# A change to a kernel

A Trainium2 kernel in raw Bass. Each change is traced through the code before it is run; then its result is given, and at the end why.

## The inputs

From the reference program:

~~~python
D_MODEL = 1024
BATCH = 1
SEQ = 1024
DEPTH = 1
CHUNK = 64
Q_BLOCK = 128
DIFF_HEADS = 4
DIFF_DH = 64
DIFF_QK_W = DIFF_HEADS * 2 * DIFF_DH
DIFF_V_W = DIFF_HEADS * 2 * DIFF_DH
GLA_HEADS = 4
GLA_DK = 64
GLA_DV = 128
GLA_QK_W = GLA_HEADS * GLA_DK
GLA_V_W = GLA_HEADS * GLA_DV
GLA_RANK = 16
GLA_GATE_NORM = 16.0
IN_WIDTHS = (DIFF_QK_W, DIFF_QK_W, DIFF_V_W,
             GLA_QK_W, GLA_QK_W, GLA_V_W, GLA_V_W, GLA_RANK,
             D_MODEL, D_MODEL)
IN_WIDTH = sum(IN_WIDTHS)
N_EXPERTS = 32
TOP_K = 4
D_FF = D_MODEL
SWIGLU_LIMIT = 7.0
SWIGLU_ALPHA = 1.702
MOE_BLOCK = 128
N_MOD = 6
EPS = 1e-6
kernel_name = 'hybrid_diffattn_gla_moe_block'
_drawn_inputs = setup_inputs
def setup_inputs(seed: int = 0) -> dict:
    key = jax.random.key(seed)
    ks = jax.random.split(key, 26)
    f32 = jnp.float32
    L, D, E, F = DEPTH, D_MODEL, N_EXPERTS, D_FF
    def nrm(k, shape, scale):
        return jax.random.normal(k, shape, f32) * scale
    return {
        'x': nrm(ks[0], (BATCH, SEQ, D), 1.0),
        'c': nrm(ks[1], (BATCH, D), 1.0),
        'w_ada': nrm(ks[2], (L, D, N_MOD * D), D ** -0.5),
        'b_ada': nrm(ks[3], (L, N_MOD * D), 0.02),
        'norm1_g': 1.0 + nrm(ks[4], (L, D), 0.1),
        'w_in': nrm(ks[5], (L, D, IN_WIDTH), D ** -0.5),
        'lambda_q1': nrm(ks[6], (L, DIFF_DH), 0.1),
        'lambda_k1': nrm(ks[7], (L, DIFF_DH), 0.1),
        'lambda_q2': nrm(ks[8], (L, DIFF_DH), 0.1),
        'lambda_k2': nrm(ks[9], (L, DIFF_DH), 0.1),
        'diff_norm_g': 1.0 + nrm(ks[10], (L, 2 * DIFF_DH), 0.1),
        'w_alpha_up': nrm(ks[11], (L, GLA_RANK, GLA_QK_W), GLA_RANK ** -0.5),
        'b_alpha': nrm(ks[12], (L, GLA_QK_W), 0.1),
        'gla_norm_g': 1.0 + nrm(ks[13], (L, GLA_DV), 0.1),
        'w_branch_diff': nrm(ks[14], (L, DIFF_V_W, D), DIFF_V_W ** -0.5),
        'w_branch_gla': nrm(ks[15], (L, GLA_V_W, D), GLA_V_W ** -0.5),
        'w_out': nrm(ks[16], (L, D, D), D ** -0.5),
        'norm2_g': 1.0 + nrm(ks[17], (L, D), 0.1),
        'w_router': nrm(ks[18], (L, D, E), D ** -0.5),
        'b_router': nrm(ks[19], (L, E), 0.01),
        'w_gate_up': nrm(ks[20], (L, E, D, 2 * F), D ** -0.5),
        'b_gate_up': nrm(ks[21], (L, E, 2 * F), 0.01),
        'w_down': nrm(ks[22], (L, E, F, D), F ** -0.5),
        'b_down': nrm(ks[23], (L, E, D), 0.01),
        'final_norm_g': 1.0 + nrm(ks[24], (D,), 0.1),
    }
def setup_inputs(seed=0):
    import zlib
    import numpy as np
    out = dict(_drawn_inputs(seed))
    spreads = {}
    factors = {'lambda_q1': 125.968,
     'lambda_k2': 142.472,
     'b_gate_up': 8.0,
     'b_down': 8.0,
     'lambda_k1': 5.047}
    for name, (base, spread) in spreads.items():
        noise = np.random.default_rng([zlib.crc32(name.encode()), seed]).standard_normal(out[name].shape)
        drawn = base * np.exp(spread * noise) if base else spread * noise
        out[name] = jnp.asarray(drawn.astype(out[name].dtype))
    for name, factor in factors.items():
        out[name] = (out[name] * factor).astype(out[name].dtype)
    return out
~~~

## The kernel

This version passes the check below. Parts that the changes do not touch are left out, as marked.

~~~python
import math
from contextlib import ExitStack
import concourse.bass as bass
from concourse import mybir
F32 = mybir.dt.float32
F32R = mybir.dt.float32r
I32 = mybir.dt.int32
U32 = mybir.dt.uint32
ALU = mybir.AluOpType
ACT = mybir.ActivationFunctionType
AX = mybir.AxisListType.X
P = 128
D = 1024
SEQ = 1024
KT = D // P
NT = SEQ // P
# ... lines 17 to 21 left out
NE = 32
TOPK = 4
FF = 1024
EPS = 1e-6
LIMIT = 7.0
# ... lines 27 to 29 left out
N = 512
SLOTS = 2
# ... lines 32 to 36 left out
CH = 4
FC = FF // CH
FIRST_K = 6
TURN_A_K = 5
GATE_MAX = LIMIT / (1.0 + math.exp(-ALPHA * LIMIT))
PASSED = []
def wait_apart(eng, sem, value):
    eng.wait_ge(sem, value)
    eng.sem_inc(PASSED[0], 1)
class Count:
    def __init__(self, eng, sem, base=0):
        self.eng, self.sem, self.base, self.n = eng, sem, base, 0
    def inc(self, ins):
        self.n += 1
        return ins.then_inc(self.sem, 1)
# ... lines 52 to 58 left out
def three(pe, out, a, w, first, last):
    pe.matmul(out, a[0], w[0], start=first, stop=False)
    pe.matmul(out, a[0], w[1], start=False, stop=False)
    return pe.matmul(out, a[1], w[0], start=False, stop=last)
def phase_modulate(nc, m):
    sem, sb = m.sem, m.scoped
# ... lines 65 to 72 left out
        cols = sb(ctx, "small_columns", [P, SMALL], F32)
        csig = sb(ctx, "csig", [P, KT], F32)
        more = sb(ctx, "wada_more", [P, 2, 2, N], F32)
# ... lines 76 to 81 left out
        one = sb(ctx, "one_column", [P, 1], F32)
        pt = m.psum(ctx, "pt0", [P, TURNED, SEQ])
        pv = m.psum(ctx, "pv0", [P, 2, N])
        ps = pv[:, 1, P:P + SMALL]
# ... lines 86 to 94 left out
        summed = sem("m_summed")
# ... lines 96 to 101 left out
        kept = sem("m_kept")
# ... lines 103 to 287 left out
    sem, sb = m.sem, m.scoped
    with ExitStack() as ctx:
        raw = m.win_raw
# ... lines 291 to 296 left out
        ps = m.psum(ctx, "ps1", [P, 4, N])
# ... lines 298 to 305 left out
        stored = [sem(f"p_stored{i}") for i in range(4)]
# ... lines 307 to 355 left out
            def piece(q, k):
                if k == 0 and q:
                    act.wait_ge(raw_in[q % 2], 16 * ((q + 1) // 2))
                act.activation(wH[:, q % 2, k], raw[:, q % 2, k], ACT.Copy).then_inc(hi, 1)
# ... lines 360 to 378 left out
            def piece(q, k):
                dve.wait_ge(hi, q * KT + k + 1)
                dve.tensor_tensor(wL[:, q % 2, k], raw[:, q % 2, k], wH[:, q % 2, k].bitcast(F32), ALU.subtract).then_inc(lo, 1)
# ... lines 382 to 444 left out
    sem, sb = m.sem, m.scoped
    G = 4
    with ExitStack() as ctx:
        raw = sb(ctx, "wg_raw", [P, KT, P], F32)
# ... lines 449 to 453 left out
        bias = sb(ctx, "a_bias", [P, 2, SEQ], F32)
# ... lines 455 to 460 left out
        at = sb(ctx, "a_at", [P, SEQ], F32)
        aT = sb(ctx, "a_aT", [P, SEQ], F32)
        sq = sb(ctx, "a_sq", [P, DV], F32)
        kept = sb(ctx, "a_kept", [P, 2 * NT, DV], F32)
# ... lines 465 to 474 left out
        on = at[:].rearrange("p (b j n) -> p b j n", b=2, j=G)
# ... lines 476 to 479 left out
        once_in = sem("a_once_in")
# ... lines 481 to 492 left out
        turned = sem("a_turned")
# ... lines 494 to 501 left out
        hi = sem("a_hi")
        lo = sem("a_lo")
# ... lines 504 to 513 left out
        U = 2 * NT
# ... lines 515 to 843 left out
    sem, sb = m.sem, m.scoped
# ... lines 845 to 869 left out
        kept = sb(ctx, "g_kept", [P, NT, HEADS, DV], F32)
        on = sb(ctx, "g_on", [P, 2, HEADS, DV], F32)
# ... lines 872 to 877 left out
        once_in = sem("g_once_in")
# ... lines 879 to 899 left out
        gated = sem("g_gated")
        summed = sem("g_summed")
# ... lines 902 to 1153 left out
    sem, sb = m.sem, m.scoped
    with ExitStack() as ctx:
        raw = m.wb_raw
# ... lines 1157 to 1161 left out
        ps = m.psum(ctx, "ps3", [P, 2, 2, N])
# ... lines 1163 to 1168 left out
        summed = sem("b_summed")
# ... lines 1170 to 1258 left out
def routing_tiles(m, ctx, name, rank_ps=None):
    r, sb, sem = Memory(), m.scoped, m.sem
# ... lines 1261 to 1268 left out
    r.at = sb(ctx, name + "_at", [P, TOPK, NE], F32)
# ... lines 1270 to 1272 left out
    r.ps = m.psum(ctx, name + "_ps", [P, 4, P])
# ... lines 1274 to 1304 left out
        ins = dve.tensor_tensor(m.so_far[:, t], m.so_far[:, t - 1], r.mask[:, b], ALU.add)
    else:
        ins = dve.tensor_copy(m.so_far[:, t], r.mask[:, b])
# ... lines 1308 to 1317 left out
        ins = dve.scalar_tensor_tensor(out=r.wc[:, b], in0=r.hot[:, b, k], scalar=w[:, k:k + 1], in1=r.wc[:, b], op0=ALU.mult, op1=ALU.add)
# ... lines 1319 to 1360 left out
def phase_out(nc, m):
    sem, sb = m.sem, m.scoped
    with ExitStack() as ctx:
        more = sb(ctx, "wo_raw", [P, 4 - OUT_AHEAD, D], F32)
        raw = [m.wo_ahead[:, k] if k < OUT_AHEAD else more[:, k - OUT_AHEAD] for k in range(4)]
# ... lines 1366 to 1368 left out
        x2 = sb(ctx, "o_x2", [P, 2, D], F32)
# ... lines 1370 to 1375 left out
        ps = m.psum(ctx, "ps4", [P, 2, D])
# ... lines 1377 to 1382 left out
        zeros = zero[:].unsqueeze(1).to_broadcast([P, 4, D // 4])
# ... lines 1384 to 1388 left out
        zero_out = sem("o_zero_out")
        once_in = sem("o_once_in")
# ... lines 1391 to 1406 left out
        stored = [sem(f"o_stored{i}") for i in range(2)]
        block = ctx.enter_context(nc.Block())
        @block.sync
        def _(sp):
# ... lines 1411 to 1419 left out
            sp.dma_start(wr[:], m.w_router[0].rearrange("(k p) n -> p k n", p=P)).then_inc(once_in, 16)
            sp.dma_start(br[:], m.b_router.to_broadcast([P, NE])).then_inc(once_in, 16)
            for t in range(NT):
# ... lines 1423 to 1438 stand in the diff
                act.wait_ge(raw_in[k % 4], 16 * (k // 4 + 1))
                act.activation(wH[:, k], raw[k % 4], ACT.Copy).then_inc(whi, 1)
# ... lines 1441 to 1556 left out
def phase_route(nc, m):
    sem, sb = m.sem, m.scoped
    ROWS = MAX_ROUNDS + 2
    with ExitStack() as ctx:
# ... lines 1561 to 1570 left out
        row = sb(ctx, "r_row", [1, 4, ROWS], F32)
        row2 = sb(ctx, "r_row2", [1, 8, ROWS], F32)
        braw = sb(ctx, "r_braw", [P, FF], F32)
        pq = sb(ctx, "r_pq", [P, 1], F32)
        pqi = sb(ctx, "r_pqi", [P, 2], I32)
        pc = m.psum(ctx, "pc5", [P, N])
# ... lines 1577 to 1582 stand in the diff
        cummed = sem("r_cummed")
        rows_in = sem("r_rows_in")
        rows_out = sem("r_rows_out")
# ... lines 1586 to 1592 stand in the diff
        def _(sp):
            for j in range(4):
                sp.dma_start(braw[j * NE:(j + 1) * NE], m.b_gate_up[0, :, (j // 2) * FF:(j // 2 + 1) * FF]).then_inc(bias_raw, 16)
            for c in range(2):
                for half in range(2):
# ... lines 1598 to 1606 stand in the diff
            c.step(pool.iota(ridi[:], [[1, ROWS]], base=0, channel_multiplier=0))
# ... lines 1608 to 1627 left out
        def _(pe):
# ... lines 1629 to 1635 left out
                ins = pe.matmul(ptab[0:1, j * ROWS:(j + 1) * ROWS], m.ones[0:NE, 0:1], rv[:, j], start=True, stop=True)
# ... lines 1637 to 1642 stand in the diff
# ... lines 1643 to 1682 left out
            for j in range(4):
                v.inc(dve.tensor_copy(m.table[:, :, j], row2[:, j]))
# ... lines 1685 to 1690 stand in the diff
                v.inc(dve.tensor_tensor(low, braw[j * NE:(j + 1) * NE], low.bitcast(F32), ALU.subtract))
# ... lines 1692 to 1696 left out
def load_gu(m, sp, e, c, b, half, done):
    w = m.w_gate_up[0].rearrange("e (k p) (g n) -> e p k g n", p=P, g=2)
    k = slice(half * (KT // 2), (half + 1) * (KT // 2))
    for g in range(2):
        src = w[bass.ds(e, 1), :, k, g, c * FC:(c + 1) * FC].rearrange("a p k n -> p (a k) n")
        sp.dma_start(m.gu_raw[:, b, k, g], src).then_inc(done, 16)
def load_dn(m, sp, e, c, b, done):
# ... lines 1704 to 1728 stand in the diff
        ys = sb(ctx, "e_y", [P, D], F32)
        warm = sb(ctx, "e_warm", [P, 1], F32)
        dest = sb(ctx, "e_dest", [P, 2, SLOTS, 2], I32)
        p_gu = m.psum(ctx, "e_pgu", [P, 2, 2, FC])
        p_dn = m.psum(ctx, "e_pdn", [P, SLOTS, D])
# ... lines 1734 to 1747 stand in the diff
        pick_used = sem("e_pick_used")
        activated = sem("e_activated")
        a_turned = sem("e_a_turned")
        a_hi_done = sem("e_a_hi_done")
        a_lo_done = sem("e_a_lo_done")
        dn_done = sem("e_dn_done")
        x_hi_done = sem("e_x_hi_done")
        x_lo_done = sem("e_x_lo_done")
        x1_hi_done = sem("e_x1_hi_done")
        x1_lo_done = sem("e_x1_lo_done")
        x_turned = sem("e_x_turned")
        xT_done = sem("e_xT_done")
        dest_kept = sem("e_dest_kept")
        y_out = sem("e_y_out")
        once_in = sem("e_once_in")
        scattered = m.scattered
# ... lines 1764 to 1766 left out
        def expert_of(eng, r):
            return entry(eng, r, 0, NE - 1)
        def rounds(eng, body):
            n = eng.value_load(m.rounds[0:1, 0:1], min_val=1, max_val=MAX_ROUNDS)
            with eng.Fori(0, n) as r:
                U = eng.snap(entry(eng, r, 3, 4 * (MAX_ROUNDS * SLOTS)))
                two = entry(eng, r, 2, 1)
                with eng.If(two > 0):
                    body(r, U, True)
                with eng.Else():
                    body(r, U, False)
            return eng.snap(entry(eng, n - 1, 3, 4 * (MAX_ROUNDS * SLOTS)) + 4 + 4 * entry(eng, n - 1, 2, 1)), n
        def units(two):
            slots = (1, 0) if two else (0,)
# ... lines 1781 to 1788 stand in the diff
                    body()
            else:
                body()
        @block.sync
        def _(sp):
            def gu(e, c, b, half):
# ... lines 1795 to 1804 stand in the diff
            def body(r, U, two, final=False):
                here = expert_of(sp, r)
# ... lines 1807 to 1815 stand in the diff
                            gu(here if c == 0 else there, (c + 3) % CH, (c + 1) % 2, half)
                        else:
                            sp.sem_inc(gu_in[(c + 1) % 2][half], 32)
                    wait_apart(sp, dn_lo_done, KD * q4 + KD * (c + 1))
                    if c < 2 or not final:
# ... lines 1821 to 1829 stand in the diff
                U = sp.snap(entry(sp, r, 3, 4 * (MAX_ROUNDS * SLOTS)))
                two = entry(sp, r, 2, 1)
# ... lines 1832 to 1835 left out
            U = sp.snap(entry(sp, end, 3, 4 * (MAX_ROUNDS * SLOTS)))
            two = entry(sp, end, 2, 1)
            with sp.If(two > 0):
                body(end, U, True, True)
            with sp.Else():
                body(end, U, False, True)
# ... lines 1842 to 1855 stand in the diff
                at = entry(pool, r, 1, NE * LIST - GROUP)
                pool.dma_start(rows[:], m.lists[bass.ds(at, GROUP), :].rearrange("(s p) c -> p s c", p=P)).then_inc(rows_in, 16)
# ... lines 1858 to 1894 left out
        def _(pe):
# ... lines 1896 to 1908 left out
            def turn_a(n):
                pe.wait_ge(activated, n + 2)
                pe.wait_ge(a_lo_done, n + 1)
# ... lines 1912 to 1918 stand in the diff
                    pe.wait_ge(y_out, blocks)
# ... lines 1920 to 1927 stand in the diff
                if half == 0:
                    pe.wait_ge(gathered[s], 16)
                for k in range(4):
                    kk = 4 * half + k
                    ins = pe.transpose(p_dn[:, s, kk * P:(kk + 1) * P], xg[:, s, kk * P:(kk + 1) * P], m.ident[:])
                ins.then_inc(x_turned, 1)
# ... lines 1934 to 1971 stand in the diff
# ... lines 1972 to 1975 left out
            def dn_piece(r, c, j):
# ... lines 1977 to 1979 left out
                act.activation(dn_hi[:, b, j], dn_raw[:, b, j], ACT.Copy).then_inc(dn_hi_done, 1)
            def stage_x(r, i):
# ... lines 1982 to 2006 stand in the diff
            act.activation(warm[:], m.eps[:], ACT.Gelu_apprx_sigmoid)
            for s in (1, 0):
                for half in range(2):
                    act.wait_ge(x_turned, 2 * (1 - s) + half + 1)
                    act.activation(xT[:, s, 4 * half:4 * half + 4].rearrange("p k n -> p (k n)"), p_dn[:, s, half * N:(half + 1) * N], ACT.Copy).then_inc(xT_done, 1)
                if s:
                    high_x1(0)
# ... lines 2014 to 2025 stand in the diff
                        todo = [("g", 1), ("g", 2), ("g", 3)]
                    if s == 1 or not two:
                        act.wait_ge(hidden, n + 2)
                    def piece():
                        if todo:
# ... lines 2031 to 2065 stand in the diff
                b = c % 2
                dve.wait_ge(gu_hi_done, count + 1)
                dve.tensor_tensor(gu_lo[:, b, 2 * j:2 * j + 2], gu_raw[:, b, 2 * j:2 * j + 2].rearrange("p k g n -> p k (g n)"),
                                  gu_hi[:, b, 2 * j:2 * j + 2].bitcast(F32), ALU.subtract).then_inc(gu_lo_done, 1)
            def dn_piece(count, c, j):
# ... lines 2071 to 2111 stand in the diff
            choose(0)
            for j in range(QG):
                gu_piece(j, 0, j)
            low_x1(0)
# ... lines 2116 to 2126 stand in the diff
                        todo = [("g", 1), ("g", 2), ("g", 3)]
                    def piece():
                        if todo:
                            kind, j = todo.pop(0)
                            if kind == "d":
# ... lines 2132 to 2168 stand in the diff
        nrm = sb(ctx, "c_nrm", [P, NT, 4], F32)
# ... lines 2170 to 2175 stand in the diff
        rooted = sem("c_rooted")
        rstd = sem("c_rstd")
        done = sem("c_done")
# ... lines 2179 to 2181 left out
        def _(sp):
            for t in range(NT):
                b = t % 2
# ... lines 2185 to 2196 stand in the diff
                ins.then_inc(biased, 1)
        @block.vector
        def _(dve):
            def scale(t):
# ... lines 2201 to 2203 left out
                dve.wait_ge(rstd, t + 1)
# ... lines 2205 to 2218 stand in the diff
        @block.scalar
# ... lines 2220 to 2230 left out
def build(nc, x, c, w_ada, b_ada, norm1_g, w_in, lambda_q1, lambda_k1, lambda_q2, lambda_k2, diff_norm_g, w_alpha_up, b_alpha,
          gla_norm_g, w_branch_diff, w_branch_gla, w_out, norm2_g, w_router, b_router, w_gate_up, b_gate_up, w_down, b_down,
          final_norm_g, out):
    with ExitStack() as ctx:
# ... lines 2235 to 2241 left out
        def dram(name, shape, dt=F32):
            return nc.dram_tensor(name, shape, dt, kind="Internal").ap()
        m.by_token = dram("proj_by_token", [4, SEQ, N])
# ... lines 2245 to 2254 stand in the diff
            phase_sems.append(nc.alloc_semaphore(name))
            return phase_sems[-1]
# ... lines 2257 to 2260 left out
        m.sem = sem
        m.scoped = lambda c, name, shape, dt: c.enter_context(nc.sbuf_tensor(name, shape, dt))
        m.psum = lambda c, name, shape: c.enter_context(nc.psum_tensor(name, shape, F32))
        sb = lambda name, shape, dt: m.scoped(ctx, name, shape, dt)
        m.gate2 = sb("gate2", [P, D], F32)
        m.ident = sb("ident", [P, P], F32)
        m.eps = sb("eps", [P, 1], F32)
        m.cols = sb("norm_cols", [P, 2], F32)
        m.csil = sb("silu_c", [P, KT], F32)
        m.wcT = sb("weights_transposed", [NE, NT, P], F32)
        m.table = sb("rounds", [1, MAX_ROUNDS + 2, 4], I32)
        m.rounds = sb("round_count", [1, 2], I32)
        vectors = ExitStack()
        m.mod = m.scoped(vectors, "mod", [P, 3 * D], F32)
        with ExitStack() as merged:
            with ExitStack() as scope:
                with ExitStack() as normed:
# ... lines 2278 to 2285 left out
                    scope.enter_context(nc.sbuf_tensor("right_pad", [P, 24], F32, side="right"))
# ... lines 2287 to 2293 left out
                m.wb_raw = ahead.enter_context(nc.sbuf_tensor("wb_raw", [P, 2, 2, HEADS, P], F32, side="right"))
# ... lines 2295 to 2303 left out
            def right(name, shape, dt):
                return routing.enter_context(nc.sbuf_tensor(name, shape, dt, side="right"))
# ... lines 2306 to 2313 left out
        vectors.close()
# ... lines 2315 to 2321 stand in the diff
            m.xg = m.scoped(raw, "e_xg", [P, SLOTS, D], F32)
            m.rows = m.scoped(raw, "e_rows", [P, SLOTS, LIST_WORDS], I32)
            kept = [nc.alloc_semaphore(f"e_kept{i}") for i in range(10)]
# ... lines 2325 to 2330 left out
            phase_sems.extend(kept)
# ... lines 2332 to 2337 stand in the diff
_INS = ["x", "c", "w_ada", "b_ada", "norm1_g", "w_in", "lambda_q1", "lambda_k1", "lambda_q2", "lambda_k2", "diff_norm_g",
# ... lines 2339 to 2355 left out
~~~

## The check

Each version is built for the chip and then run in the instruction-level simulator with its race detector on. The run must end, and the outputs must be finite and agree with the reference within bounds. A version can fail by a data race, a semaphore race, a deadlock, NaN or inf, wrong values, a read of memory that it has not written, or a refusal by the build. The simulator fills memory that was never written with NaN and refuses most reads of bytes that still belong to an earlier tile. The race detector takes semaphore waits and drains, with what follows from them, as order. Queue order serves between TensorE's matmuls and transposes, except in the row-tile case below; on another engine it does not order a compute instruction's write after an earlier compute instruction's read, whatever the distance. It also counts as data races, when nothing orders them, two engines on one PSUM bank and 32-partition quadrant, reads included; two matmuls from different row tiles of one tiling mode into one bank and quadrant; and two Pool instructions in which different Q7 cores both read or both write the same 16 partitions, the cores being counted from each operand's start partition. A wait on an engine's compute instruction covers its earlier compute instructions. Most reads of SBUF or PSUM bytes last written under another tensor's name are refused, padding included.

## Change 1, to the kernel above

~~~diff
--- before.py
+++ after.py
@@ -1423,16 +1423,18 @@
                 rows = slice(t * P, (t + 1) * P)
                 if t == 0:
                     sp.wait_ge(zeroed, 1)
+                sp.dma_start(m.y_sum[rows, :].rearrange("p (a n) -> p a n", a=4), zeros).then_inc(zero_out, 16)
+                if t == 0:
                     sp.dma_start(m.y_sum[SEQ:SEQ + P, :].rearrange("p (a n) -> p a n", a=4), zeros).then_inc(zero_out, 16)
                 sp.wait_ge(added, t + 1)
-                sp.dma_start(m.y_sum[rows, :], x2[:, t % 2]).then_inc(stored[t % 2], 16)
+                sp.dma_start(m.x2[rows, :], x2[:, t % 2]).then_inc(stored[t % 2], 16)
                 if t + 2 < NT:
                     sp.dma_start(xt[:, t % 2], m.x[0, (t + 2) * P:(t + 3) * P, :]).then_inc(x_in[t % 2], 16)
                 sp.wait_ge(h2_done, t + 1)
                 sp.dma_start(m.h2[rows, :], h2[:, t % 2]).then_inc(stored[t % 2], 16)
             for b in range(2):
                 sp.wait_ge(stored[b], 32 * (NT // 2))
-            sp.wait_ge(zero_out, 16)
+            sp.wait_ge(zero_out, 16 * (NT + 1))
         @block.scalar
         def _(act):
             for k in range(KT):
@@ -1577,6 +1579,7 @@
         pw = m.psum(ctx, "pw5", [P, N])
         ptab = m.psum(ctx, "pt5", [P, N])
         pe_of = m.psum(ctx, "pe5", [P, N])
+        pb = m.psum(ctx, "pb5", [P, 2, 2 * KT, NE])
         pool_set = sem("r_pool_set")
         filled = sem("r_filled")
         cum_in = sem("r_cum_in")
@@ -1586,7 +1589,7 @@
         xg_set = sem("r_xg_set")
         bias_raw = sem("r_bias_raw")
         bias_up = sem("r_bias_up")
-        bias_kept = sem("r_bias_kept")
+        bias_turned = sem("r_bias_turned")
         bias_hi = sem("r_bias_hi")
         block = ctx.enter_context(nc.Block())
         @block.sync
@@ -1598,9 +1601,6 @@
                     load_gu(m, sp, 0, c, c, half, m.gu_in[c][half])
                 load_dn(m, sp, 0, c, c, m.dn_in[c])
             sp.wait_ge(bias_up, 1)
-            for j in range(2):
-                sp.dma_start(m.hidden_bias[:, j * FF:(j + 1) * FF], braw[2 * j * NE:(2 * j + 1) * NE]).then_inc(bias_kept, 16)
-            sp.wait_ge(bias_kept, 32)
         @block.gpsimd
         def _(pool):
             c = Count(pool, pool_set)
@@ -1637,6 +1637,11 @@
             pe.matmul(pe_of[:, 0:ROWS], m.ones[0:NE, :], rv[:, 0], start=True, stop=True)
             pe.matmul(ptab[0:1, 4 * ROWS:4 * ROWS + 1], m.ones[0:NE, 0:1], cnt[:, 0:1], start=True, stop=True).then_inc(rows_out, 1)
             turn_weights(pe, m, r, LAST, 0)
+            pe.wait_ge(bias_up, 1)
+            for j in range(2 * KT):
+                rows = slice(j // KT * 2 * NE, (j // KT * 2 + 1) * NE)
+                ins = pe.transpose(pb[:, j // KT, j % KT], braw[rows, j % KT * P:(j % KT + 1) * P], m.ident[rows, rows])
+            ins.then_inc(bias_turned, 1)
         @block.vector
         def _(dve):
             v = Count(dve, r.vec)
@@ -1685,6 +1690,8 @@
             v.inc(dve.tensor_copy(m.rounds[:, 0:1], ptab[0:1, 4 * ROWS:4 * ROWS + 1]))
             v.step(dve.tensor_scalar(m.rounds[:, 1:2], ptab[0:1, 4 * ROWS:4 * ROWS + 1], -1.0, None, ALU.add))
             keep_weights(dve, m, r, LAST, 0)
+            dve.wait_ge(bias_turned, 1)
+            v.inc(dve.tensor_copy(m.bias_cols[:].rearrange("p e (g j) -> p g j e", g=2), pb[:, :, 0:KT]))
             dve.wait_ge(bias_hi, 1)
             for j in (1, 3):
                 low = m.bias_hl[j * NE:(j + 1) * NE]
@@ -1704,25 +1711,23 @@
     w = m.w_down[0].rearrange("e (k p) n -> e p k n", p=P)
     kd = FC // P
     sp.dma_start(m.dn_raw[:, b], w[bass.ds(e, 1), :, c * kd:(c + 1) * kd, :].rearrange("a p k n -> p (a k) n")).then_inc(done, 16)
-def load_bias(m, sp, e, c, b, done):
-    w = m.hidden_bias.rearrange("e (g n) -> e g n", g=2)
-    sp.dma_start(m.gu_bias[:, b], w[bass.ds(e, 1), :, c * FC:(c + 1) * FC].to_broadcast([P, 2, FC])).then_inc(done, 16)
 def phase_experts(nc, m):
     sem, sb = m.sem, m.scoped
     KD = FC // P
     QG = 4
     with ExitStack() as ctx:
-        gu_raw, dn_raw, bias, pick = m.gu_raw, m.dn_raw, m.gu_bias, m.pick
+        gu_raw, dn_raw, pick = m.gu_raw, m.dn_raw, m.pick
         gu_hi = sb(ctx, "e_gu_hi", [P, 2, KT, 2 * FC], F32R)
         gu_lo = sb(ctx, "e_gu_lo", [P, 2, KT, 2 * FC], F32R)
         dn_hi = sb(ctx, "e_dn_hi", [P, 2, KD, D], F32R)
         dn_lo = sb(ctx, "e_dn_lo", [P, 2, KD, D], F32R)
         xg, rows = m.xg, m.rows
         xT = sb(ctx, "e_xT", [P, SLOTS, KT, P], F32)
-        x_hi = sb(ctx, "e_x_hi", [P, SLOTS, KT, P], F32R)
-        x_lo = sb(ctx, "e_x_lo", [P, SLOTS, KT, P], F32R)
-        a_hi = sb(ctx, "e_a_hi", [P, KD, P], F32R)
-        a_lo = sb(ctx, "e_a_lo", [P, KD, P], F32R)
+        x_hi = sb(ctx, "e_x_hi", [P, KT, SLOTS, P], F32R)
+        x_lo = sb(ctx, "e_x_lo", [P, KT, SLOTS, P], F32R)
+        a_hi = sb(ctx, "e_a_hi", [P, 2, 2, P], F32R)
+        a_lo = sb(ctx, "e_a_lo", [P, 2, 2, P], F32R)
+        bcol = sb(ctx, "e_bias", [P, 2 * KT], F32)
         gb = sb(ctx, "e_gb", [P, 2, FC], F32)
         sg = sb(ctx, "e_sg", [P, FC], F32)
         av = sb(ctx, "e_act", [P, FC], F32)
@@ -1734,14 +1739,13 @@
         p_at = m.psum(ctx, "e_pat", [P, N])
         p_xt = m.psum(ctx, "e_pxt", [P, N])
         gu_in, dn_in, gathered, rows_in = m.gu_in, m.dn_in, m.gathered, m.rows_in
-        bias_in = [sem(f"e_bias_in{i}") for i in range(2)]
+        bias_set = sem("e_bias_set")
         gu_hi_done = sem("e_gu_hi_done")
         gu_lo_done = sem("e_gu_lo_done")
         dn_hi_done = sem("e_dn_hi_done")
         dn_lo_done = sem("e_dn_lo_done")
         hidden = sem("e_hidden")
         x_half_used = sem("e_x_half_used")
-        with_bias = sem("e_with_bias")
         up_clamped = sem("e_up_clamped")
         swished = sem("e_swished")
         picked = sem("e_picked")
@@ -1781,8 +1785,6 @@
             seq = [(c, s) for c in range(CH) for s in slots]
             for l, (c, s) in enumerate(seq):
                 yield l, c, s, s == 0, seq[l - 1]
-        def by_pe(two, c):
-            return not two or c == 0
         def after_first(eng, r, l, body):
             if l == 0:
                 with eng.If(r > 0):
@@ -1795,10 +1797,6 @@
                 load_gu(m, sp, e, c, b, half, gu_in[b][half])
             def dn(e, c, b):
                 load_dn(m, sp, e, c, b, dn_in[b])
-            def bs(e, c, b):
-                load_bias(m, sp, e, c, b, bias_in[b])
-            for b in range(2):
-                sp.sem_inc(bias_in[b], 16)
             for half in range(2):
                 wait_apart(sp, gu_lo_done, (half + 1) * QG // 2)
                 gu(0, 2, 0, half)
@@ -1807,9 +1805,6 @@
                 there = None if final else expert_of(sp, r + 1)
                 q4 = sp.snap(4 * r)
                 for c in range(CH):
-                    if two and c < CH - 1:
-                        wait_apart(sp, with_bias, U + 2 * c + 2)
-                        bs(here, c + 1, (c + 1) % 2)
                     for half in range(2):
                         wait_apart(sp, gu_lo_done, QG * q4 + QG * (c + 1) + (half + 1) * QG // 2)
                         if c == 0 or not final:
@@ -1821,9 +1816,6 @@
                         dn(here if c < 2 else there, (c + 2) % CH, c % 2)
                     else:
                         sp.sem_inc(dn_in[c % 2], 16)
-                if not two:
-                    sp.sem_inc(bias_in[0], 16)
-                    sp.sem_inc(bias_in[1], 32)
             n = sp.value_load(m.rounds[0:1, 0:1], min_val=1, max_val=MAX_ROUNDS)
             end = sp.value_load(m.rounds[0:1, 1:2], min_val=0, max_val=MAX_ROUNDS)
             with sp.Fori(0, end) as r:
@@ -1842,14 +1834,14 @@
             wait_apart(sp, gu_lo_done, 16 * n + 4)
             sp.dma_start(m.c_bd, m.b_down[0]).then_inc(once_in, 16)
             sp.dma_start(m.c_gf, m.final_g.rearrange("(a d) -> a d", a=1).to_broadcast([P, D])).then_inc(once_in, 16)
-            wait_apart(sp, once_in, 32)
+            for t in range(2):
+                sp.dma_start(m.c_x2[:, t], m.x2[t * P:(t + 1) * P, :]).then_inc(once_in, 16)
+            wait_apart(sp, once_in, 64)
             for half in range(2):
                 wait_apart(sp, gu_in[0][half], 64 * n + 64)
                 wait_apart(sp, gu_in[1][half], 64 * n + 32)
             for b in range(2):
                 wait_apart(sp, dn_in[b], 32 * n + 16)
-            wait_apart(sp, bias_in[0], 16 * n + 16)
-            wait_apart(sp, bias_in[1], 32 * n + 16)
         @block.gpsimd
         def _(pool):
             def fetch(r):
@@ -1912,7 +1904,7 @@
                 for k in range(KD):
                     ins = pe.transpose(p_at[:, k * P:(k + 1) * P], av[:, k * P:(k + 1) * P], m.ident[:])
                 ins.then_inc(a_turned, 1)
-            def down(n, q, blocks, c, s):
+            def down(n, b, q, blocks, c):
                 pe.wait_ge(a_lo_done, n + 2)
                 pe.wait_ge(dn_lo_done, KD * q + KD)
                 if c == 0:
@@ -1920,8 +1912,19 @@
                 for half in range(2):
                     cols = slice(half * N, (half + 1) * N)
                     for k in range(KD):
-                        ins = three(pe, p_dn[:, s, cols], (a_hi[:, k], a_lo[:, k]), (dn_hi[:, c % 2, k, cols], dn_lo[:, c % 2, k, cols]),
+                        ins = three(pe, p_dn[:, 0, cols], (a_hi[:, b, k], a_lo[:, b, k]), (dn_hi[:, c % 2, k, cols], dn_lo[:, c % 2, k, cols]),
                                     c == 0 and k == 0, c == CH - 1 and k == KD - 1)
+                ins.then_inc(dn_done, 1)
+            def down_both(n, b, q, blocks, c, t):
+                pe.wait_ge(a_lo_done, n + 2)
+                pe.wait_ge(dn_lo_done, KD * q + t + 1)
+                if c == 0 and t == 0:
+                    pe.wait_ge(y_out, blocks)
+                for s in (1, 0):
+                    for half in range(2):
+                        cols = slice(half * N, (half + 1) * N)
+                        ins = three(pe, p_dn[:, s, cols], (a_hi[:, b, s], a_lo[:, b, s]), (dn_hi[:, c % 2, t, cols], dn_lo[:, c % 2, t, cols]),
+                                    c == 0 and t == 0, c == CH - 1 and t == KD - 1)
                 ins.then_inc(dn_done, 1)
             for i in range(4):
                 s, half = 1 - i // 2, i % 2
@@ -1934,38 +1937,56 @@
             def body(r, U, two):
                 B = pe.snap(U // 4)
                 q4 = pe.snap(4 * r)
+                def second(n, l, c, t):
+                    if two:
+                        down_both(n, l % 2, q4 + c, B + 2, c, t)
+                    else:
+                        down(n, l % 2, q4 + c, B + 2, c)
                 for l, c, s, last, (pc, ps) in units(two):
                     n = U + l
+                    t = 1 - s
                     pe.wait_ge(up_clamped, n + 1)
-                    if c == 0 and s == 1:
-                        pe.wait_ge(x1_lo_done, r + 1)
                     for k in range(KT):
-                        if c == 0 and s == 0 and k % (KT // 2) == 0:
+                        if l == 0 and k % (KT // 2) == 0:
                             pe.wait_ge(x_lo_done, 2 * r + 2 * k // KT + 1)
-                        if k == (TURN_A_K if l else 3):
-                            after_first(pe, r, l, lambda: turn_a(n - 1))
+                            if two:
+                                pe.wait_ge(x1_lo_done, 2 * r + 2 * k // KT + 1)
+                        if l and not two and k == TURN_A_K:
+                            turn_a(n - 1)
                         if k == FIRST_K and s == 0 and c >= 2:
                             turn_x(r + 1, 2 * c - 3)
                         if (s == 1 or not two) and k % 2 == 0:
                             pe.wait_ge(gu_lo_done, QG * q4 + QG * c + k // 2 + 1)
-                        if k == KT // 2 and by_pe(two, c):
-                            if l == 0:
-                                pe.wait_ge(picked, 2 * r + 2)
+                        if not two:
+                            if k == KT // 2:
+                                if l == 0:
+                                    pe.wait_ge(picked, 2 * r + 2)
+                                for g in range(2):
+                                    ins = pe.matmul(p_gu[:, l % 2, g], pick[:, g], m.bias_hl[:, c * FC:(c + 1) * FC], start=False, stop=False)
+                                if c == CH - 1:
+                                    ins.then_inc(pick_used, 1)
+                            ins = three(pe, p_gu[:, l % 2].rearrange("p g n -> p (g n)"), (x_hi[:, k, 0], x_lo[:, k, 0]),
+                                        (gu_hi[:, c % 2, k], gu_lo[:, c % 2, k]), k == 0, k == KT - 1)
+                        else:
                             for g in range(2):
-                                ins = pe.matmul(p_gu[:, l % 2, g], pick[:, g], m.bias_hl[:, c * FC:(c + 1) * FC], start=False, stop=False)
-                            if (c, s) == ((0, 0) if two else (CH - 1, 0)):
-                                ins.then_inc(pick_used, 1)
-                        ins = three(pe, p_gu[:, l % 2].rearrange("p g n -> p (g n)"), (x_hi[:, s, k], x_lo[:, s, k]),
-                                    (gu_hi[:, c % 2, k], gu_lo[:, c % 2, k]), k == 0, k == KT - 1)
+                                cols = slice(g * FC + t * P, g * FC + (t + 1) * P)
+                                ins = three(pe, p_gu[:, l % 2, g], (gu_hi[:, c % 2, k, cols], gu_lo[:, c % 2, k, cols]),
+                                            (x_hi[:, k].rearrange("p s n -> p (s n)"), x_lo[:, k].rearrange("p s n -> p (s n)")),
+                                            k == 0 and g == 0, k == KT - 1 and g == 1)
                         if c == CH - 1 and last and k == KT // 2 - 1:
                             ins.then_inc(x_half_used, 1)
                     ins.then_inc(hidden, 1)
-                    after_first(pe, r, l, lambda: down(n - 1, q4 + (pc if l else -1), B + 2, pc, ps))
+                    if l:
+                        second(n - 1, l - 1, pc, 1 - ps)
                     if s == 0 and c in (1, 2):
                         turn_x(r + 1, 2 * c - 2)
-            total, n = rounds(pe, body)
-            turn_a(total - 1)
-            down(total - 1, 4 * n - 1, 0, CH - 1, 0)
+                if two:
+                    pe.sem_inc(a_turned, 2 * CH)
+                    pe.sem_inc(pick_used, 1)
+                else:
+                    turn_a(n)
+                second(n, l, c, t)
+            rounds(pe, body)
         @block.scalar
         def _(act):
             def gu_piece(r, c, j):
@@ -1982,25 +2003,38 @@
                 count = 4 * r + i
                 act.wait_ge(x_turned, count + 1)
                 act.activation(xT[:, 1 - i // 2, 4 * (i % 2):4 * (i % 2) + 4].rearrange("p k n -> p (k n)"), p_xt[:], ACT.Copy).then_inc(xT_done, 1)
-            def swish(n, parity, on_pe):
-                if on_pe:
-                    act.wait_ge(hidden, n + 3)
-                    act.wait_ge(activated, n + 1)
-                    act.activation(sg[:], p_gu[:, parity, 0], ACT.Gelu_apprx_sigmoid).then_inc(swished, 1)
+            def swish(n, l, r, two, tile):
+                act.wait_ge(hidden, n + 3)
+                act.wait_ge(activated, n + 1)
+                if two:
+                    act.wait_ge(bias_set, r + 1)
+                    act.activation(sg[:], p_gu[:, l % 2, 0], ACT.Gelu_apprx_sigmoid, bias=bcol[:, tile:tile + 1])
+                    act.activation(gb[:, 0], p_gu[:, l % 2, 1], ACT.Identity, bias=bcol[:, KT + tile:KT + tile + 1]).then_inc(swished, 1)
                 else:
-                    act.wait_ge(with_bias, n + 3)
-                    act.activation(sg[:], gb[:, 0], ACT.Gelu_apprx_sigmoid).then_inc(swished, 1)
+                    act.activation(sg[:], p_gu[:, l % 2, 0], ACT.Gelu_apprx_sigmoid).then_inc(swished, 1)
             def high_x(r, half):
                 act.wait_ge(xT_done, 4 * r + 4 + half)
                 k = slice(half * (KT // 2), (half + 1) * (KT // 2))
-                act.activation(x_hi[:, 0, k], xT[:, 0, k], ACT.Copy).then_inc(x_hi_done, 1)
+                act.activation(x_hi[:, k, 0], xT[:, 0, k], ACT.Copy).then_inc(x_hi_done, 1)
             def high_x1(r):
                 act.wait_ge(xT_done, 4 * r + 3)
-                act.activation(x_hi[:, 1], xT[:, 1], ACT.Copy).then_inc(x1_hi_done, 1)
-            def high_a(n):
-                act.wait_ge(a_turned, n + 1)
-                act.wait_ge(dn_done, n + 2)
-                act.activation(a_hi[:].rearrange("p k n -> p (k n)"), p_at[:, 0:FC], ACT.Copy).then_inc(a_hi_done, 1)
+                act.activation(x_hi[:, :, 1], xT[:, 1], ACT.Copy).then_inc(x1_hi_done, 2)
+            def high_x1_half(r, half):
+                k = slice(half * (KT // 2), (half + 1) * (KT // 2))
+                act.wait_ge(xT_done, 4 * r + 3)
+                act.activation(x_hi[:, k, 1], xT[:, 1, k], ACT.Copy).then_inc(x1_hi_done, 1)
+            def high_a(n, l, two):
+                if two:
+                    act.wait_ge(activated, n + 2)
+                else:
+                    act.wait_ge(a_turned, n + 1)
+                act.wait_ge(dn_done, n + 1)
+                act.activation(a_hi[:, l % 2].rearrange("p k n -> p (k n)"), av[:] if two else p_at[:, 0:FC], ACT.Copy).then_inc(a_hi_done, 1)
+            def evacuate(n, s, blocks, kept):
+                act.wait_ge(dn_done, n + 3)
+                act.wait_ge(scattered, 16 * blocks + 16)
+                act.wait_ge(dest_kept, kept)
+                act.activation(ys[:], p_dn[:, s], ACT.Copy, scale=dest[:, 0, s, 1:2].bitcast(F32)).then_inc(y_out, 1)
             act.sem_inc(xT_done, 1)
             for j in range(QG):
                 gu_piece(0, 0, j)
@@ -2014,12 +2048,15 @@
             high_x(0, 0)
             high_x(0, 1)
             def body(r, U, two):
+                B = act.snap(U // 4)
                 act.activation(warm[:], m.eps[:], ACT.Gelu_apprx_sigmoid)
                 for l, c, s, last, (pc, ps) in units(two):
                     n = U + l
                     nc_, nr = ((c + 1) % CH, r + (c == CH - 1))
                     if not two:
                         todo = [("g", 0), ("g", 1), ("g", 2), ("g", 3), ("d", 0), ("d", 1)]
+                        if c == CH - 1:
+                            todo = todo[0:2] + todo[4:6] + todo[2:4]
                     elif s == 1:
                         todo = [("g", 0), ("d", 0), ("d", 1)]
                     else:
@@ -2031,35 +2068,43 @@
                             kind, j = todo.pop(0)
                             if kind == "d":
                                 if j == 0:
-                                    act.wait_ge(dn_done, n + 1)
+                                    act.wait_ge(dn_done, n if two and c else n + 1)
                                 dn_piece(r, c, j)
                             else:
                                 gu_piece(nr, nc_, j)
                     piece()
                     if l:
-                        swish(n - 1, (l - 1) % 2, by_pe(two, pc))
+                        swish(n - 1, l - 1, r, two, KD * pc + 1 - ps)
                         piece()
                         piece()
-                    after_first(act, r, l, lambda: high_a(n - 1))
+                        high_a(n - 1, l - 1, two)
                     if s == 0 and c >= 2:
                         stage_x(r + 1, 2 * c - 3)
-                    if (c, s) == ((CH - 1, 0) if two else (CH - 2, 0)):
+                    if not two and c == CH - 2:
                         high_x1(r + 1)
                     if (c, s) == (CH - 1, 0):
                         act.wait_ge(x_half_used, r + 2)
                         high_x(r + 1, 0)
+                        if two:
+                            high_x1_half(r + 1, 0)
                         piece()
-                        act.wait_ge(hidden, n + 3)
+                        swish(n, l, r, two, KD * c + 1 - s)
                         high_x(r + 1, 1)
-                        swish(n, l % 2, by_pe(two, c))
+                        high_a(n, l, two)
+                        if two:
+                            high_x1_half(r + 1, 1)
+                    if l == 1:
+                        after_first(act, r, 0, lambda: evacuate(n - 2, 0, B - 1, 2 * r))
                     while todo:
                         piece()
                     if s == 0 and c in (1, 2):
                         if c == 1:
-                            act.wait_ge(x1_lo_done, r + 1)
+                            act.wait_ge(x1_lo_done, 2 * r + 2)
                         stage_x(r + 1, 2 * c - 2)
+                if two:
+                    evacuate(n, 1, B, 2 * r + 2)
             total, n = rounds(act, body)
-            high_a(total - 1)
+            evacuate(total - 1, 0, act.snap(total // 4) - 1, 2 * n)
         @block.vector
         def _(dve):
             def gu_piece(count, c, j):
@@ -2071,41 +2116,30 @@
                 b = c % 2
                 dve.wait_ge(dn_hi_done, count + 1)
                 dve.tensor_tensor(dn_lo[:, b, j], dn_raw[:, b, j], dn_hi[:, b, j].bitcast(F32), ALU.subtract).then_inc(dn_lo_done, 1)
-            def with_biases(n, c, parity, r):
-                dve.wait_ge(hidden, n + 3)
-                dve.wait_ge(bias_in[c % 2], r * 32 + (16 * (c // 2) + 32) if c % 2 else r * 16 + 32)
-                dve.tensor_tensor(gb[:], p_gu[:, parity], bias[:, c % 2], ALU.add).then_inc(with_bias, 1)
-                dve.wait_ge(with_bias, n + 3)
-                dve.tensor_scalar(gb[:, 1], gb[:, 1], 1.0 - LIMIT, 1.0 + LIMIT, ALU.max, ALU.min).then_inc(up_clamped, 1)
-            def activate(n, parity, on_pe):
+            def activate(n, l, two):
                 dve.wait_ge(swished, n + 1)
-                if on_pe:
-                    dve.tensor_scalar(gb[:, 1], p_gu[:, parity, 1], 1.0 - LIMIT, 1.0 + LIMIT, ALU.max, ALU.min).then_inc(up_clamped, 1)
-                    dve.sem_inc(with_bias, 1)
+                dve.tensor_scalar(gb[:, 1], gb[:, 0] if two else p_gu[:, l % 2, 1], 1.0 - LIMIT, 1.0 + LIMIT, ALU.max, ALU.min).then_inc(up_clamped, 1)
                 dve.wait_ge(up_clamped, n + 3)
                 dve.scalar_tensor_tensor(out=av[:], in0=sg[:], scalar=GATE_MAX, in1=gb[:, 1], op0=ALU.min, op1=ALU.mult).then_inc(activated, 1)
             def low_x1(r):
-                dve.wait_ge(x1_hi_done, r + 1)
-                dve.tensor_tensor(x_lo[:, 1], xT[:, 1], x_hi[:, 1].bitcast(F32), ALU.subtract).then_inc(x1_lo_done, 1)
+                dve.wait_ge(x1_hi_done, 2 * r + 2)
+                dve.tensor_tensor(x_lo[:, :, 1], xT[:, 1], x_hi[:, :, 1].bitcast(F32), ALU.subtract).then_inc(x1_lo_done, 2)
+            def low_x1_half(r, half):
+                k = slice(half * (KT // 2), (half + 1) * (KT // 2))
+                dve.wait_ge(x1_hi_done, 2 * r + half + 1)
+                dve.tensor_tensor(x_lo[:, k, 1], xT[:, 1, k], x_hi[:, k, 1].bitcast(F32), ALU.subtract).then_inc(x1_lo_done, 1)
             def low_x(r, half):
                 k = slice(half * (KT // 2), (half + 1) * (KT // 2))
                 dve.wait_ge(x_hi_done, 2 * r + half + 1)
-                dve.tensor_tensor(x_lo[:, 0, k], xT[:, 0, k], x_hi[:, 0, k].bitcast(F32), ALU.subtract).then_inc(x_lo_done, 1)
-            def low_a(n):
+                dve.tensor_tensor(x_lo[:, k, 0], xT[:, 0, k], x_hi[:, k, 0].bitcast(F32), ALU.subtract).then_inc(x_lo_done, 1)
+            def low_a(n, l, two):
                 dve.wait_ge(a_hi_done, n + 1)
-                dve.tensor_tensor(a_lo[:].rearrange("p k n -> p (k n)"), p_at[:, 0:FC], a_hi[:].rearrange("p k n -> p (k n)").bitcast(F32),
-                                  ALU.subtract).then_inc(a_lo_done, 1)
+                dve.tensor_tensor(a_lo[:, l % 2].rearrange("p k n -> p (k n)"), av[:] if two else p_at[:, 0:FC],
+                                  a_hi[:, l % 2].rearrange("p k n -> p (k n)").bitcast(F32), ALU.subtract).then_inc(a_lo_done, 1)
             def choose(r):
                 for g in range(2):
                     rows_ = slice(g * 2 * NE, (g + 1) * 2 * NE)
                     dve.tensor_copy(pick[rows_, g], m.pick_of[rows_, bass.ds(r, 1)].to_broadcast([2 * NE, P])).then_inc(picked, 1)
-            def evacuate(n, s, blocks, kept):
-                dve.wait_ge(dn_done, n + 3)
-                dve.wait_ge(scattered, 16 * blocks + 16)
-                dve.wait_ge(dest_kept, kept)
-                dve.scalar_tensor_tensor(out=ys[:], in0=p_dn[:, s], scalar=dest[:, 0, s, 1:2].bitcast(F32), in1=m.gate2[:], op0=ALU.mult,
-                                         op1=ALU.mult).then_inc(y_out, 1)
-            dve.sem_inc(with_bias, 2)
             dve.sem_inc(up_clamped, 2)
             dve.sem_inc(activated, 1)
             dve.sem_inc(a_lo_done, 1)
@@ -2116,11 +2150,17 @@
             low_x(0, 0)
             low_x(0, 1)
             def body(r, U, two):
-                B = dve.snap(U // 4)
+                if two:
+                    here = expert_of(dve, r)
+                    dve.tensor_copy(bcol[:], m.bias_cols[:, bass.ds(here, 1), :].rearrange("p a j -> p (a j)")).then_inc(bias_set, 1)
+                else:
+                    dve.sem_inc(bias_set, 1)
                 for l, c, s, last, (pc, ps) in units(two):
                     n = U + l
                     if not two:
                         todo = [("g", 0), ("g", 1), ("g", 2), ("g", 3), ("d", 0), ("d", 1)]
+                        if c == CH - 1:
+                            todo = todo[0:2] + todo[4:6] + todo[2:4]
                     elif s == 1:
                         todo = [("g", 0), ("d", 0), ("d", 1)]
                     else:
@@ -2132,37 +2172,35 @@
                                 dn_piece(8 * r + KD * c + j, c, j)
                             else:
                                 gu_piece(16 * r + QG * (c + 1) + j, c + 1, j)
-                    if l and not by_pe(two, pc):
-                        with_biases(n - 1, pc, (l - 1) % 2, r)
                     piece()
                     if l:
-                        activate(n - 1, (l - 1) % 2, by_pe(two, pc))
+                        activate(n - 1, l - 1, two)
                         piece()
-                    after_first(dve, r, l, lambda: low_a(n - 1))
-                    if (c, s) == ((CH - 1, 0) if two else (CH - 2, 0)):
+                        low_a(n - 1, l - 1, two)
+                    if not two and c == CH - 2:
                         low_x1(r + 1)
                     if (c, s) == (CH - 1, 0):
+                        piece()
                         low_x(r + 1, 0)
-                        if not by_pe(two, c):
-                            with_biases(n, c, l % 2, r)
+                        if two:
+                            low_x1_half(r + 1, 0)
+                        else:
+                            piece()
+                        activate(n, l, two)
                         low_x(r + 1, 1)
-                        activate(n, l % 2, by_pe(two, c))
+                        low_a(n, l, two)
+                        if two:
+                            low_x1_half(r + 1, 1)
                         dve.wait_ge(pick_used, r + 1)
                         choose(r + 1)
-                    if l == 1:
-                        after_first(dve, r, 0, lambda: evacuate(n - 2, 0, B - 1, 2 * r))
                     while todo:
                         piece()
-                if two:
-                    evacuate(n - 1, 1, B, 2 * r + 2)
-            total, n = rounds(dve, body)
-            low_a(total - 1)
-            evacuate(total - 1, 0, dve.snap(total // 4) - 1, 2 * n)
+            rounds(dve, body)
 def phase_combine(nc, m):
     sem, sb = m.sem, m.scoped
     with ExitStack() as ctx:
         y = sb(ctx, "c_y", [P, 2, D], F32)
-        bd, gf = m.c_bd, m.c_gf
+        bd, gf, x2 = m.c_bd, m.c_gf, m.c_x2
         acc = sb(ctx, "c_acc", [P, 2, D], F32)
         res = sb(ctx, "c_res", [P, 2, D], F32)
         sq = sb(ctx, "c_sq", [P, D], F32)
@@ -2170,6 +2208,7 @@
         ps = m.psum(ctx, "ps7", [P, 2, D])
         y_in = [sem(f"c_y_in{i}") for i in range(2)]
         biased = sem("c_biased")
+        summed = sem("c_summed")
         gated = sem("c_gated")
         x3 = sem("c_x3")
         sumsq = sem("c_sumsq")
@@ -2185,12 +2224,13 @@
                 if t >= 2:
                     sp.wait_ge(x3, t - 1)
                 sp.dma_start(y[:, b], m.y_sum[t * P:(t + 1) * P, :]).then_inc(y_in[b], 16)
+                if t >= 2:
+                    sp.dma_start(x2[:, b], m.x2[t * P:(t + 1) * P, :]).then_inc(y_in[b], 16)
         @block.tensor
         def _(pe):
-            pe.wait_ge(gated, 1)
             for t in range(NT):
                 if t >= 2:
-                    pe.wait_ge(x3, t - 1)
+                    pe.wait_ge(summed, t - 1)
                 for half in range(2):
                     cols = slice(half * N, (half + 1) * N)
                     ins = pe.matmul(ps[:, t % 2, cols], m.wcT[:, t], bd[:, cols], start=True, stop=True)
@@ -2205,14 +2245,17 @@
                 if t >= 2:
                     dve.wait_ge(out_done[b], 16 * (t // 2))
                 dve.scalar_tensor_tensor(out=res[:, b], in0=acc[:, b], scalar=nrm[:, t, 2:3], in1=gf, op0=ALU.mult, op1=ALU.mult).then_inc(done, 1)
-            dve.tensor_tensor(bd, bd, m.gate2[0:NE], ALU.mult).then_inc(gated, 1)
             for t in range(NT):
                 b = t % 2
-                dve.wait_ge(y_in[b], 16 * (t // 2 + 1))
+                dve.wait_ge(y_in[b], 32 * (t // 2) + 16)
                 dve.wait_ge(biased, t + 1)
                 if t >= 2:
                     dve.wait_ge(done, t - 1)
-                dve.tensor_tensor(acc[:, b], y[:, b], ps[:, b], ALU.add).then_inc(x3, 1)
+                dve.tensor_tensor(acc[:, b], y[:, b], ps[:, b], ALU.add).then_inc(summed, 1)
+                dve.wait_ge(summed, t + 1)
+                dve.tensor_tensor(acc[:, b], acc[:, b], m.gate2[:], ALU.mult).then_inc(gated, 1)
+                dve.wait_ge(gated, t + 1)
+                dve.tensor_tensor(acc[:, b], acc[:, b], x2[:, b], ALU.add).then_inc(x3, 1)
                 if t:
                     scale(t - 1)
             scale(NT - 1)
@@ -2245,10 +2288,10 @@
         m.qkT = dram("qk_transposed", [2, N, SEQ])
         m.gatesT = dram("gates_transposed", [4, N, SEQ])
         m.lrT = dram("low_rank_transposed", [RANK, SEQ])
+        m.x2 = dram("residual", [SEQ, D])
         m.h2 = dram("ffn_input", [SEQ, D])
         m.lists = dram("expert_lists", [NE * LIST, LIST_WORDS], I32)
-        m.hidden_bias = dram("hidden_bias", [NE, 2 * FF])
-        m.y_sum = dram("residual_sum", [SEQ + P, D])
+        m.y_sum = dram("expert_sum", [SEQ + P, D])
         PASSED[:] = [nc.alloc_semaphore("passed")]
         phase_sems = []
         def sem(name):
@@ -2315,7 +2358,7 @@
         with ExitStack() as raw:
             m.gu_raw = m.scoped(raw, "gu_raw", [P, 2, KT, 2, FC], F32)
             m.dn_raw = m.scoped(raw, "dn_raw", [P, 2, FC // P, D], F32)
-            m.gu_bias = m.scoped(raw, "gu_bias", [P, 2, 2, FC], F32)
+            m.bias_cols = m.scoped(raw, "bias_columns", [P, NE, 2 * KT], F32)
             m.bias_hl = m.scoped(raw, "bias_hi_lo", [P, FF], F32R)
             m.pick_of = m.scoped(raw, "round_expert", [P, 64], F32)
             m.pick = m.scoped(raw, "picked_rows", [P, 2, P], F32R)
@@ -2332,6 +2375,7 @@
             routing.close()
             flat = m.gu_raw[:].rearrange("p b k g n -> p (b k g n)")
             m.c_bd, m.c_gf = flat[0:NE, 0:D], flat[:, D:2 * D]
+            m.c_x2 = flat[:, 2 * D:4 * D].rearrange("p (t n) -> p t n", t=2)
             phase_experts(nc, m)
             end_phase()
             phase_combine(nc, m)
~~~

### Trace

1. Hunks, in the diff's order.
- phase_out: zeros go to all `y_sum` rows, `x2` goes to new DRAM `m.x2`, `zero_out` target 144.
- phase_route: new PSUM `pb` [P,2,16,32] and `bias_turned`; the `hidden_bias` store is removed; 16 PE transposes of `braw`; DVE copy into `m.bias_cols`.
- experts tiles: `x_hi/x_lo` become [P,KT,SLOTS,P], `a_hi/a_lo` are doubled, `bcol` and `bias_set` are new; `bias_in`, `with_bias`, `by_pe`, `load_bias` go.
- SP: bias loads removed; `c_x2` prefetch, `once_in` 64.
- PE: `down_both`, weights stationary in two-slot rounds, `sem_inc` of `a_turned` and `pick_used`, last down moved inside the round.
- ACT: biased `swish`, `high_x1_half`, `high_a` from `av`, `evacuate` moved in, piece order, `dn_done` wait.
- DVE: `bcol` copy, matching low pieces.
- combine: `summed`, gate applied after the sum, `x2` loads on `y_in`.
- build: `m.x2`, `bias_cols`, `c_x2`.

2. phase_out. Eight row stores plus the spare block give 9×16 = 144 = `16 * (NT + 1)`. All are issued after `wait_ge(zeroed, 1)` and hit disjoint rows. `stored` keeps two DMAs per tile.

3. Do the transposes collide in `pb`? Each g spans 16×32×4 = 2048 B, one bank. j=0..7 use rows 0:32 into g=0, j=8..15 use rows 64:96 into g=1. The Trainium skill (PSUM — Partial Sum Buffer) forbids different row tiles in one bank; here each has its own. The printed tiles around it are whole banks. PE reads after `bias_up`, the wait that guarded the removed store of the same rows; its producer is left out. DVE waits `bias_turned` and reads only the written `0:KT`. So `bias_cols[p,e,8g+j] = braw[64g+e,128j+p]`. Four banks plus two plus the routing tile's one make 7 on printed lines.

4. Offsets. The starting increments of `hidden`, `dn_done`, `y_out`, `x_half_used` are left out. Kept waits (`hidden, n + 3`, `dn_done, n + 3` in `evacuate`) fix unit n at n+3. Printed DVE increments give clamp n+3, `activated` n+2, `a_lo_done` n+2. Dropping `bias_in` and `with_bias` removes increments and waits together; the `hidden, n + 3` waits that went with them now sit in `swish`.

5. Two-slot values. `p_gu[:, l%2]` is 512 fp32, one bank. Only k=0,g=0 starts; the same skill page says later groups on disjoint columns then find clear bits and overwrite, which fits g=1. For l=0, t=0: columns 0:128 and 256:384, bias columns 0 and 8. For l=7: c=3, t=1, tile 7, columns 7 and 15. The output is [features, (s n)], so `a_hi[:, b, s]` is the stationary operand against `dn_hi[:, c%2, t]`. Each (s, half) of `p_dn` is its own bank, started at c=0,t=0. The indices agree.

6. Is `p_gu` overwritten while read? Unit n+2 waits `up_clamped` n+3, the clamp of n, which waited `swished` n+1. Rounds have 4 or 8 units, so parity carries over.

7. `sg`, `gb`, `av`. `swish(n)` waits `activated` n+1, so activate(n-1) has finished reading `sg` and both halves of `gb`. The new SBUF readers of `av` are high_a(n-1) and low_a(n-1). The first precedes `swish(n)` on ACT and is covered by `swished`. The second is a same-engine read before a write; `dve.wait_ge(up_clamped, n + 3)` waits on a later DVE instruction and covers it.

8. `a_hi[:, l%2]`: last read by down(n-2), which gives `dn_done` n+1, exactly the wait in `high_a`. `a_lo` follows through `a_hi_done`.

9. `dn_hi` with `n if two and c else n + 1`. c=2, n=U+4: chunk 0's last reader is unit U+1, giving U+4. c=1, n=U+2: unit U-1 gives U+2. c=0: chunk 2 of the round before ends at most at unit U-2, giving U+1. `down_both` waits 8r+2c+t+1, the count after piece j=t. All three cases meet.

10. `x_hi`. In two-slot rounds both slots are now read to the last unit. Half 0 is rewritten after `x_half_used` (k=3, after g=1), half 1 after `swish(n)` waits `hidden` n+3. `x1_*` counts: prologue 2, each round 2 (one increment of 2 or two of 1). PE needs 2r+1 and 2r+2; the `xT` slot-1 restage waits 2r+2. The Trainium skill (Trainium Kernel Development and Optimization) gives compute increments as 1. The printed lines show no check on `then_inc(..., 2)`, so a refusal remains a residual risk, not a finding.

11. Sequencer increments. `a_turned` +8 follows PE's waits on `a_lo_done`, which come after every earlier ACT wait on it; the next one-slot unit needs U+1. `pick_used`: earlier `pick` readers were covered by DVE's wait of their own round. `bias_set`: a `sem_inc` in round r+1 comes after DVE waited `swished`, hence after ACT's wait at r+1. The `bcol` rewrite follows the same `swished` wait. No wait can be met by two different increments.

12. Cycles. Two-slot l=1: ACT runs swish(U), high_a(U), evacuate(U-1) needing `dn_done` U+2, already issued at the end of the earlier round; PE's `down_both(U)` then gets `y_out` B+2. Round end: high_a(n), low_a(n), `second(n)`, evacuate(n,1); DVE's `pick_used` comes before `second(n)` on PE. One-slot c=3: ACT g0, g1, d0, d1, swish(n), high_a(n) needing `turn_a(n)`; DVE g0, g1, d0, d1, activate(n), so `activated` n+2 arrives and down(n) has its `dn_lo`. The g and d counts stay ascending. The Pool lines behind `scattered` and `dest_kept` are left out; the wait values for blocks and kept are unchanged.

13. `evacuate` on ACT reads PSUM with an fp32 [P,1] SBUF scale. PE rewrites `p_dn` only after `y_out`, and `ys` is guarded by `scattered`.

14. `c_x2` is elements 2048:4096 of `gu_raw`, the upper half of buffer 0, under the same tensor name. The loads follow `gu_lo_done` 16n+4, the total count, and the final round issues no later load there.

15. Combine. `y_in` waits: t=0 16, t=2 48, t=6 112, each the full sum, and new DMAs follow `x3` t-1, the last read of `x2[:, b]`. `ps` is freed by `summed`. The three `acc` steps are chained by waits. (y+bias)·gate2+x2 equals the earlier sum.

16. SBUF: -4096+2048+2048+64, a growth of 64 B.

17. Weighing. No race, cycle or index error follows from the printed lines. The riskiest new access is the write of `av` after low_a's read, closed by `dve.wait_ge(up_clamped, n + 3)`; next is `pb`, closed by one bank per row tile. What remains is the increment of 2 and the left-out Pool code. The version is expected to pass.

Verdict before the run: it passes the check (chance of passing: 72 in 100).

### Result

The version passed the check. It also gave the right result on a Trainium2 chip.

## Why change 1 passed

A near version failed with a data race:

~~~text
PsumBankConflict: PSUM bank conflict (core 0): PE WRITE(pb5) and the earlier PE WRITE(pb5) both use PSUM bank 6, partitions 0-31, and nothing orders them: the earlier instruction is PE instruction #3736 and engine PE is only synchronized with PE instructions through #3721. PSUM collision: two Tensor Engine matmuls from different row tiles (stationary operands at SBUF partitions 0 and 64, tiling mode 32x128) write the same PSUM bank quadrant (partitions 0-127 and 0-127) without ordering. The PE array runs different row tiles of one tiling mode concurrently; on trn2 this is NRT error 1004 (PSUM_COLLISION) at 4 or more fp32 columns per matmul and silently wrong sums at 1-2 columns.
[cut]
~~~

From that version to this one:

~~~diff
--- before.py
+++ after.py
@@ -1580,5 +1580,5 @@
         ptab = m.psum(ctx, "pt5", [P, N])
         pe_of = m.psum(ctx, "pe5", [P, N])
-        pb = m.psum(ctx, "pb5", [P, 2 * KT, NE])
+        pb = m.psum(ctx, "pb5", [P, 2, 2 * KT, NE])
         pool_set = sem("r_pool_set")
         filled = sem("r_filled")
@@ -1641,5 +1641,5 @@
             for j in range(2 * KT):
                 rows = slice(j // KT * 2 * NE, (j // KT * 2 + 1) * NE)
-                ins = pe.transpose(pb[:, j], braw[rows, j % KT * P:(j % KT + 1) * P], m.ident[rows, rows])
+                ins = pe.transpose(pb[:, j // KT, j % KT], braw[rows, j % KT * P:(j % KT + 1) * P], m.ident[rows, rows])
             ins.then_inc(bias_turned, 1)
         @block.vector
@@ -1692,5 +1692,5 @@
             keep_weights(dve, m, r, LAST, 0)
             dve.wait_ge(bias_turned, 1)
-            v.inc(dve.tensor_copy(m.bias_cols[:].rearrange("p e j -> p j e"), pb[:]))
+            v.inc(dve.tensor_copy(m.bias_cols[:].rearrange("p e (g j) -> p g j e", g=2), pb[:, :, 0:KT]))
             dve.wait_ge(bias_hi, 1)
             for j in (1, 3):
@@ -1973,5 +1973,5 @@
                                 ins = three(pe, p_gu[:, l % 2, g], (gu_hi[:, c % 2, k, cols], gu_lo[:, c % 2, k, cols]),
                                             (x_hi[:, k].rearrange("p s n -> p (s n)"), x_lo[:, k].rearrange("p s n -> p (s n)")),
-                                            k == 0 and g == 0, k == KT - 1)
+                                            k == 0 and g == 0, k == KT - 1 and g == 1)
                         if c == CH - 1 and last and k == KT // 2 - 1:
                             ins.then_inc(x_half_used, 1)
~~~

The place most open to a break is the new transposition of `braw` into `pb`. The stationary rows are 0:32 for j=0..7 and 64:96 for j=8..15, which are two row tiles. The Trainium skill (PSUM — Partial Sum Buffer) states that two TensorE writes from different row tiles of one tiling mode into one bank and quadrant collide, and the check gives them no queue order.

The near version declared `[P, 2 * KT, NE]`: 16×32×4 = 2048 B per partition, a single bank, written by all sixteen `pe.transpose(pb[:, j], ...)`. Its message names two PE writes of `pb5` in bank 6, with stationary operands at partitions 0 and 64. Only the `pe.transpose` line writes `pb`, with rows from partition 0 for j below 8 and from 64 for j from 8 up, so the pair is one of each; the later instruction's id is not printed. Message and skill page agree, and at 32 fp32 columns both point to error 1004 on a chip (no chip run of the near version is shown).

This version declares `[P, 2, 2 * KT, NE]` and writes `pb[:, j // KT, j % KT]`. Each `j // KT` spans 2048 B, so each row tile has its own bank, of which 1024 B is written. The copy waits on `bias_turned` and reads only `pb[:, :, 0:KT]`. The last hunk between the two versions changes only the stop flag of the `p_gu` matmuls and touches no write of `pb`.

The trace in hindsight. The forecast was right. Step 3 decided it, with one 2048 B bank per row tile of `pb`; step 17 ranked that risk second, behind `av`, though it is what the near version broke.

The result settles step 10's doubt: `then_inc(..., 2)` was built and gave the right result on the chip. It also settles the Pool code left open in steps 12 and 17.

Left-out lines carried step 3 (the producer of `bias_up`, the count of banks, the bank alignment of `pb`), step 4 (offsets inferred from kept waits) and step 12 (`scattered`, `dest_kept`).

To carry over. When TensorE transposes or matmuls of one tiling mode take stationary operands that start at different partitions (here 0 and 64) and write one PSUM tensor with no wait or explicit drain between them, compute the bytes per partition and check that no two row tiles write the same 2 KiB bank and 32-partition quadrant (here each has its own bank).
